# A change to a kernel

A Trainium2 kernel in Tile. Each change is traced through the code before it is run; then its result is given, and at the end why.

## The inputs

From the reference program:

~~~python
D_MODEL = 1024
BATCH = 1
SEQ = 1024
DEPTH = 1
CHUNK = 64
N_MIXERS = 2
EXPAND = 2
D_INNER = EXPAND * D_MODEL
SC_WIDTH = 3
SSD_HEAD_DIM = 64
SSD_HEADS = D_INNER // SSD_HEAD_DIM
SSD_GROUPS = 8
SSD_HPG = SSD_HEADS // SSD_GROUPS
SSD_STATE = 128
SSD_CONV = 4
SSD_XBC = D_INNER + 2 * SSD_GROUPS * SSD_STATE
SSD_IN = D_INNER + SSD_XBC + SSD_HEADS
N_SC_LAYERS = (DEPTH + N_MIXERS - 1) // N_MIXERS
N_SSD_LAYERS = DEPTH // N_MIXERS
EPS = 1e-6
kernel_name = "hybrid_shortconv_ssd_sandwich"
_drawn_inputs = setup_inputs
def setup_inputs(seed: int = 0) -> dict:
    key = jax.random.key(seed)
    ks = jax.random.split(key, 16)
    f32 = jnp.float32
    x = jax.random.normal(ks[0], (BATCH, SEQ, D_MODEL), f32)
    pre_norm = 1.0 + 0.02 * jax.random.normal(ks[1], (DEPTH, D_MODEL), f32)
    post_norm = 1.0 + 0.02 * jax.random.normal(ks[2], (DEPTH, D_MODEL), f32)
    sc_w_in = jax.random.normal(ks[3], (N_SC_LAYERS, D_MODEL, 4 * D_INNER), f32) * D_MODEL ** -0.5
    sc_conv_w = jax.random.normal(ks[4], (N_SC_LAYERS, SC_WIDTH, D_INNER), f32) * SC_WIDTH ** -0.5
    sc_w_out = jax.random.normal(ks[5], (N_SC_LAYERS, D_INNER, D_MODEL), f32) * D_INNER ** -0.5
    ssd_w_in = jax.random.normal(ks[6], (N_SSD_LAYERS, D_MODEL, SSD_IN), f32) * D_MODEL ** -0.5
    ssd_conv_w = jax.random.normal(ks[7], (N_SSD_LAYERS, SSD_CONV, SSD_XBC), f32) * SSD_CONV ** -0.5
    ssd_conv_b = 0.01 * jax.random.normal(ks[8], (N_SSD_LAYERS, SSD_XBC), f32)
    dt0 = jnp.exp(jax.random.uniform(ks[9], (N_SSD_LAYERS, SSD_HEADS), f32,
                                     math.log(1e-3), math.log(1e-1)))
    ssd_dt_bias = dt0 + jnp.log(-jnp.expm1(-dt0))
    ssd_a_log = jnp.log(jax.random.uniform(ks[10], (N_SSD_LAYERS, SSD_HEADS), f32, 1.0, 16.0))
    ssd_d_skip = 1.0 + 0.1 * jax.random.normal(ks[11], (N_SSD_LAYERS, SSD_HEADS), f32)
    ssd_norm = 1.0 + 0.02 * jax.random.normal(ks[12], (N_SSD_LAYERS, D_INNER), f32)
    ssd_w_out = jax.random.normal(ks[13], (N_SSD_LAYERS, D_INNER, D_MODEL), f32) * D_INNER ** -0.5
    return {"x": x, "pre_norm": pre_norm, "post_norm": post_norm,
            "sc_w_in": sc_w_in, "sc_conv_w": sc_conv_w, "sc_w_out": sc_w_out,
            "ssd_w_in": ssd_w_in, "ssd_conv_w": ssd_conv_w, "ssd_conv_b": ssd_conv_b,
            "ssd_dt_bias": ssd_dt_bias, "ssd_a_log": ssd_a_log, "ssd_d_skip": ssd_d_skip,
            "ssd_norm": ssd_norm, "ssd_w_out": ssd_w_out}
def setup_inputs(seed=0):
    import zlib
    import numpy as np
    out = dict(_drawn_inputs(seed))
    spreads = {}
    factors = {}
    for name, (base, spread) in spreads.items():
        noise = np.random.default_rng([zlib.crc32(name.encode()), seed]).standard_normal(out[name].shape)
        drawn = base * np.exp(spread * noise) if base else spread * noise
        out[name] = __import__('jax').numpy.asarray(drawn.astype(out[name].dtype))
    for name, factor in factors.items():
        out[name] = (out[name] * factor).astype(out[name].dtype)
    return out
~~~

## The kernel

This version passes the check below.

~~~python
from contextlib import ExitStack
import concourse.bass as bass
import concourse.tile as tile
from concourse import mybir
from concourse.masks import make_identity
from concourse._compat import with_exitstack
F32 = mybir.dt.float32
F32R = mybir.dt.float32r
BF16 = mybir.dt.bfloat16
AF = mybir.ActivationFunctionType
ALU = mybir.AluOpType
EPS = 1e-6
WARM = 20
@with_exitstack
def kernel_body(
    ctx: ExitStack,
    tc: tile.TileContext,
    x: bass.AP,
    pre_norm: bass.AP,
    post_norm: bass.AP,
    w_in: bass.AP,
    conv_w: bass.AP,
    w_out: bass.AP,
    out: bass.AP,
):
    nc = tc.nc
    P = 128
    _, L, D = x.shape
    CI = w_out.shape[1]
    NT = L // P
    NK = D // P
    NC = CI // P
    HB = 512
    NE = D // HB
    TAPS = conv_w.shape[1]
    KH = NK // 2
    TH = NT // 2
    Z, BG, CG, V = 0, 1, 2, 3
    assert L == 2 * HB and D == 2 * HB and NK == NT == 8
    xf = x.rearrange("b l d -> (b l) d")
    of = out.rearrange("b l d -> (b l) d")
    wiv = w_in[0].rearrange("(k p) n -> p k n", p=P)
    wov = w_out[0].rearrange("(c p) n -> p c n", p=P)
    const = ctx.enter_context(tc.tile_pool(name="const", bufs=1))
    small = ctx.enter_context(tc.tile_pool(name="small", bufs=2))
    up = ctx.enter_context(tc.tile_pool(name="up", bufs=7))
    wp = ctx.enter_context(tc.tile_pool(name="wp", bufs=3))
    raw = ctx.enter_context(tc.tile_pool(name="raw", bufs=3))
    psum = ctx.enter_context(tc.tile_pool(name="psum", bufs=8, space=bass.MemoryType.PSUM))
    dram = ctx.enter_context(tc.tile_pool(name="dram", bufs=1, space=bass.MemoryType.DRAM))
    ctx.enter_context(tc.manual_schedule())
    def bank(name):
        return psum.tile([P, HB], F32, tag="bank", name=name)
    def flat(t):
        return t.rearrange("p a b -> p (a b)")
    ident = const.tile([P, P], F32, tag="ident", name="ident")
    eps_t = const.tile([P, 1], F32, tag="eps_t", name="eps_t")
    cw = const.tile([P, TAPS * NC], F32, tag="cw", name="cw")
    y_d = dram.tile([P, NC, L], F32, tag="y_d", name="y_d")
    def rstd_start(ss, name, n=1):
        sd = small.tile([P, n], F32, tag=f"sd{n}", name=f"sd_{name}")
        nc.scalar.activation(sd, ss, AF.Sqrt, bias=eps_t)
        return sd, ss, name, n
    def rstd_finish(started):
        sd, ss, name, n = started
        def col(tag):
            return small.tile([P, n], F32, tag=f"{tag}{n}", name=f"{tag}_{name}")
        ve, r0, r2, nt, hr, rs = (col(tag) for tag in ("ve", "r0", "r2", "nt", "hr", "rs"))
        nc.vector.tensor_scalar(ve, ss, EPS, None, op0=ALU.add)
        nc.vector.reciprocal(r0, sd)
        nc.vector.tensor_mul(r2, r0, r0)
        nc.vector.tensor_scalar(hr, r0, -0.5, None, op0=ALU.mult)
        nc.vector.tensor_mul(nt, r2, ve)
        nc.vector.scalar_tensor_tensor(rs, nt, 3.0, hr, op0=ALU.subtract, op1=ALU.mult)
        return rs
    PAIRS = [(c, tys) for c in range(NC) for tys in ((CG, V), (Z, BG))]
    raws, sums, wt = {}, {}, {}
    def fetch(p, rows=(0, 1)):
        if p >= len(PAIRS):
            return
        c, tys = PAIRS[p]
        if p not in raws:
            raws[p] = raw.tile([P, 2, NK, P], F32, tag="raw", name=f"raw_{p}")
        for n in rows:
            c0 = tys[n] * CI + c * P
            nc.sync.dma_start(raws[p][:, n], wiv[:, :, c0 : c0 + P])
    def add_s(p, part):
        if p >= len(PAIRS):
            return
        r = raws[p]
        a11, a12, a21, a22 = (flat(r[:, n, k * KH : (k + 1) * KH]) for n in (0, 1) for k in (0, 1))
        if part == 0:
            sums[p] = raw.tile([P, 4, HB], F32, tag="sum", name=f"sum_{p}", bufs=1)
        s = sums[p]
        if part == 0:
            nc.gpsimd.tensor_add(s[:, 1], a21, a22)
            nc.gpsimd.tensor_sub(s[:, 0], s[:, 1], a11)
        else:
            nc.gpsimd.tensor_sub(s[:, 2], a11, a21)
            nc.gpsimd.tensor_sub(s[:, 3], a12, s[:, 0])
    def split(src, hi, lo):
        nc.scalar.copy(hi, src)
        nc.vector.tensor_sub(lo, src, hi.bitcast(F32))
    def split_w(p, part):
        if p >= len(PAIRS):
            return
        n = 2 * HB if part < 3 else HB
        tag = "w8" if part < 3 else "w4"
        t = wp.tile([P, 2, n], F32R, tag=tag, name=f"w{part}_{p}", bufs=3 if part < 3 else 2)
        if part == 0:
            src = flat(raws[p][:, 0])
        elif part == 3:
            src = flat(raws[p][:, 1, KH:])
        else:
            src = flat(sums[p][:, 2 * (part - 1) : 2 * part])
        split(src, t[:, 0], t[:, 1])
        wt[p, part] = t
    WHERE = {"a": (0, 0), "b": (0, HB), "c": (1, 0), "e": (1, HB), "d": (2, 0), "f": (2, HB), "g": (3, 0)}
    ORDER = "abcedfg"
    UH, UL = {}, {}
    def new_u(i):
        u = up.tile([P, 2, KH, HB], F32R, tag="u", name=f"u_{i}")
        UH[i], UL[i] = u[:, 0], u[:, 1]
    for i in ORDER[:-1]:
        new_u(i)
    banks = {}
    def product(p, i, ks=None):
        part, off = WHERE[i]
        w = wt[p, part]
        which = {"b": "y", "e": "v", "f": "v"}.get(i, "x")
        first = i in "abe"
        if first and (p, which) not in banks:
            banks[p, which] = bank(f"p{which}_{p}")
        ps = banks[p, which]
        for k in range(KH) if ks is None else ks:
            hi = w[:, 0, off + k * P : off + (k + 1) * P]
            lo = w[:, 1, off + k * P : off + (k + 1) * P]
            last = k == KH - 1
            nc.tensor.matmul(ps, lo, UH[i][:, k], start=first and k == 0, stop=False, skip_group_check=True)
            nc.tensor.matmul(ps, hi, UL[i][:, k], start=False, stop=False, skip_group_check=True)
            nc.tensor.matmul(ps, hi, UH[i][:, k], start=False, stop=last, skip_group_check=True)
    sn, cvs = {}, {}
    def snap(p, i):
        t = snp.tile([P, HB], F32, tag="sn", name=f"sn{i}_{p}", bufs=5)
        nc.scalar.copy(t, banks[p, "v" if i == "e" else "x"])
        sn[p, i] = t
    def tap(c, j):
        i = j * NC + c
        return cw[:, i : i + 1]
    def after(p, i):
        c = p // 2
        x_, v_ = banks[p, "x"], banks.get((p, "v"))
        if i in "ace":
            snap(p, i)
        if i == "b":
            t = sn[p, "a"]
            nc.vector.tensor_add(t, banks[p, "y"], t)
            if p % 2:
                nc.scalar.activation(t, t, AF.Silu)
        elif i == "d":
            t = sn[p, "e"]
            nc.vector.tensor_add(t, x_, t)
            if p % 2:
                nc.gpsimd.tensor_mul(t, t, cvs[c][:, HB:])
        elif i == "f":
            t = sn[p, "c"]
            nc.vector.tensor_add(t, v_, t)
            if p % 2:
                nc.scalar.activation(t, t, AF.Silu)
                nc.gpsimd.tensor_mul(cvs[c][:, HB:], t, sn[p, "e"])
            else:
                nc.gpsimd.tensor_mul(gpad[:, TAPS - 1 + HB :], t, sn[p, "e"])
        elif i == "g":
            if p % 2:
                cv = cvs[c][:, :HB]
                nc.vector.tensor_mul(cv, x_, cv)
                nc.vector.tensor_mul(cv, cv, sn[p, "a"])
                nc.sync.dma_start(y_d[:, c], cvs.pop(c))
            else:
                nc.vector.tensor_mul(gpad[:, TAPS - 1 : TAPS - 1 + HB], x_, sn[p, "a"])
                conv(c)
    idle = small.tile([P, P], F32, tag="idle", name="idle", bufs=1)
    nc.vector.memset(idle, 0.0)
    nc.gpsimd.memset(eps_t, EPS)
    make_identity(nc, ident)
    warm = small.tile([P, 1], F32, tag="sd1", name="warm")
    nc.scalar.activation(warm, eps_t, AF.Sqrt)
    mixed = ExitStack()
    snp = mixed.enter_context(tc.tile_pool(name="snp", bufs=1, reuse_waits="tile"))
    head = ExitStack()
    hp = head.enter_context(tc.tile_pool(name="head", bufs=1, reuse_waits="tile"))
    xa = hp.tile([P, TH, D], F32, tag="xa", name="xa")
    xb = up.tile([P, TH, D], F32, tag="u", name="xb")
    xs = [xa[:, t] for t in range(TH)] + [xb[:, t] for t in range(TH)]
    rows = wp.tile([P, 2, P], F32, tag="w4", name="rows", bufs=2)
    grow, cw_rows = rows[:NK, 0], rows[: TAPS * NC, 1]
    junk = wp.tile([P, D], F32, tag="w4", name="junk", bufs=2)
    sq = small.tile([P, NT], F32, tag="sq", name="sq", bufs=1)
    gcol = small.tile([P, NK], F32, tag="gcol", name="gcol", bufs=1)
    def load_x(t):
        nc.sync.dma_start(xs[t], xf[t * P : (t + 1) * P, :])
    load_x(0)
    nc.sync.dma_start(grow, pre_norm.rearrange("a (k p) -> (a k) p", p=P))
    for t in range(1, TH):
        load_x(t)
    fetch(0)
    for t in range(TH, NT):
        load_x(t)
    nc.sync.dma_start(cw_rows, conv_w[0].rearrange("t (c p) -> (t c) p", p=P))
    fetch(1)
    fetch(2)
    pw = bank("pw")
    for _ in range(WARM):
        nc.tensor.matmul(pw[:, :P], idle, idle, start=True, stop=True)
    pg = bank("pg")
    nc.tensor.transpose(pg[:, :NK], grow, ident[:NK, :NK])
    nc.vector.tensor_copy(gcol, pg[:, :NK])
    def square(t):
        nc.scalar.activation(junk, xs[t], AF.Square, scale=D ** -0.5, accum_out=sq[:, t : t + 1])
    def root(ts):
        return rstd_start(sq[:, ts[0] : ts[-1] + 1], f"pre{ts[0]}", len(ts))
    def col(half, k):
        return half[:, :, k * P : (k + 1) * P]
    def by_tile(a):
        return a.rearrange("p (t l) -> p t l", t=TH)
    pk = {}
    def high(i, kk, src, scale):
        nc.scalar.activation(UH[i][:, kk], src, AF.Copy, scale=scale)
    def low(i, kk, src, scale):
        nc.vector.scalar_tensor_tensor(
            UL[i][:, kk], src, scale, UH[i][:, kk].bitcast(F32), op0=ALU.mult, op1=ALU.subtract
        )
    def keep(k, scalar):
        g = gcol[:, k : k + 1]
        if scalar:
            nc.scalar.activation(col(xa, k), by_tile(pk[k]), AF.Copy, scale=g)
        else:
            nc.vector.tensor_scalar(col(xa, k), by_tile(pk[k]), g, None, op0=ALU.mult)
    def turn(k, t):
        if k not in pk:
            pk[k] = bank(f"pk_{k}")
        nc.tensor.transpose(pk[k][:, t * P : (t + 1) * P], xs[t][:, k * P : (k + 1) * P], ident)
    plain_w = {}
    def split_plain(p, n):
        if (p, n) == (1, 1):
            t = raw.tile([P, 2, D], F32R, tag="sum", name=f"wn{n}_{p}", bufs=1)
        else:
            t = wp.tile([P, 2, D], F32R, tag="w8", name=f"wn{n}_{p}", bufs=3)
        split(flat(raws[p][:, n]), t[:, 0], t[:, 1])
        plain_w[p, n] = t
    def plain(p, n, half, part):
        i = "abef"[2 * half + part]
        if (p, n, half) not in banks:
            banks[p, n, half] = bank(f"pp_{p}_{n}_{half}")
        ps, w = banks[p, n, half], plain_w[p, n]
        for kk in range(KH):
            k = part * KH + kk
            hi, lo = (w[:, h, k * P : (k + 1) * P] for h in (0, 1))
            nc.tensor.matmul(ps, lo, UH[i][:, kk], start=part == 0 and kk == 0, stop=False, skip_group_check=True)
            nc.tensor.matmul(ps, hi, UL[i][:, kk], start=False, stop=False, skip_group_check=True)
            nc.tensor.matmul(ps, hi, UH[i][:, kk], start=False, stop=kk == KH - 1, skip_group_check=True)
    def plain_snap(p, n):
        t = snp.tile([P, HB], F32, tag="sn", name=f"sp{n}_{p}", bufs=5)
        nc.scalar.copy(t, banks[p, n, 0])
        sn[p, n] = t
    def plain_add(p, n):
        nc.vector.tensor_add(sn[p, n], banks[p, n, 1], sn[p, n])
    for t in range(TH):
        square(t)
        rs = rstd_finish(root([t]))
        nc.vector.tensor_scalar(xs[t], xs[t], rs, None, op0=ALU.mult)
        for k in range(NK - 1):
            turn(k, t)
    split_plain(0, 0)
    def high_k(k):
        high("ab"[k // KH], k % KH, pk[k], gcol[:, k : k + 1])
    def low_k(k):
        low("ab"[k // KH], k % KH, pk[k], gcol[:, k : k + 1])
    high_k(0)
    low_k(0)
    keep(0, True)
    for k in (1, 2, 3):
        high_k(k)
        low_k(k)
        if k == 2:
            keep(1, False)
    split_plain(0, 1)
    plain(0, 0, 0, 0)
    for t in range(TH):
        turn(NK - 1, t)
    plain(0, 1, 0, 0)
    square(TH)
    for k in range(KH, NK):
        high_k(k)
        low_k(k)
        if k == 4:
            keep(2, False)
        if k == 5:
            square(TH + 1)
            keep(3, False)
        if k == 6:
            keep(4, True)
            keep(5, False)
        if k == 7:
            square(TH + 2)
            keep(6, True)
            keep(7, False)
    plain_snap(0, 0)
    plain_snap(0, 1)
    plain(0, 0, 0, 1)
    plain(0, 1, 0, 1)
    square(TH + 3)
    started = root(list(range(TH, NT)))
    rs = rstd_finish(started)
    dg = small.tile([P, TH, P], F32, tag="dg", name="dg", bufs=1)
    for t in range(TH):
        nc.vector.tensor_scalar(dg[:, t], ident, rs[:, t : t + 1], None, op0=ALU.mult)
    for n in (0, 1):
        split_plain(1, n)
    def turn2(kk):
        both = []
        for k in (kk, kk + KH):
            pt = bank(f"pt_{k}")
            for t in range(TH):
                nc.tensor.matmul(
                    pt[:, t * P : (t + 1) * P], xb[:, t, k * P : (k + 1) * P], dg[:, t], start=True, stop=True,
                    skip_group_check=True,
                )
            both.append(pt)
        return both
    def second(kk, p12, p22):
        t1, t2, b11 = col(xb, kk), col(xb, kk + KH), col(xa, kk)
        g1, g2 = gcol[:, kk : kk + 1], gcol[:, kk + KH : kk + KH + 1]
        nc.vector.scalar_tensor_tensor(t1, by_tile(p12), g1, b11, op0=ALU.mult, op1=ALU.subtract)
        high("f", kk, p22, g2)
        nc.vector.scalar_tensor_tensor(t2, by_tile(p22), g2, t1, op0=ALU.mult, op1=ALU.subtract)
        nc.scalar.copy(by_tile(UH["e"][:, kk]), t1)
        low("f", kk, p22, g2)
        nc.vector.tensor_sub(by_tile(UL["e"][:, kk]), t1, by_tile(UH["e"][:, kk]).bitcast(F32))
    for kk, (n, part) in enumerate(((0, 0), (1, 0), (0, 1), (1, 1))):
        plain(1, n, 0, part)
        ptk = turn2(kk)
        if part == 0:
            plain_snap(1, n)
        second(kk, *ptk)
    def cols4(half, q, j):
        ks = slice((q * KH + 2 * j) * P, (q * KH + 2 * j + 2) * P)
        return half[:, :, ks].rearrange("p t (k l) -> p k t l", k=2)
    def t_split(i, half, q):
        for j in range(2):
            hi, lo = (u[i][:, 2 * j : 2 * j + 2].rearrange("p k (t l) -> p k t l", t=TH) for u in (UH, UL))
            src = cols4(half, q, j)
            nc.scalar.copy(hi, src)
            nc.vector.tensor_sub(lo, src, hi.bitcast(F32))
    def t_sub(q):
        for j in range(2):
            b, t2 = cols4(xa, q, j), cols4(xb, 1, j)
            if q == 0:
                nc.gpsimd.tensor_sub(b, t2, b)
            else:
                nc.gpsimd.tensor_sub(b, b, t2)
    for n in (0, 1):
        for part in (0, 1):
            plain(1, n, 1, part)
    t_sub(0)
    t_split("c", xb, 1)
    t_sub(1)
    t_split("d", xa, 0)
    new_u("g")
    t_split("g", xa, 1)
    plain_add(1, 0)
    plain_add(1, 1)
    pc = bank("pcw")
    nc.tensor.transpose(pc[:, : TAPS * NC], cw_rows, ident[: TAPS * NC, : TAPS * NC])
    nc.scalar.copy(cw, pc[:, : TAPS * NC])
    head.close()
    tmp = mixed.enter_context(tc.tile_pool(name="tmp", bufs=1, reuse_waits="tile"))
    gpad = tmp.tile([P, TAPS - 1 + L], F32, tag="gpad", name="gpad")
    nc.vector.memset(gpad[:, : TAPS - 1], 0.0)
    fetch(3)
    fetch(4)
    add_s(2, 0)
    split_w(2, 0)
    for n in (0, 1):
        for part in (0, 1):
            plain(0, n, 1, part)
    add_s(2, 1)
    split_w(2, 3)
    plain_add(0, 0)
    plain_add(0, 1)
    def conv(c):
        cv = tmp.tile([P, L], F32, tag="cv", name=f"cv_{c}", bufs=2)
        nc.scalar.activation(cv, gpad[:, :L], AF.Copy, scale=tap(c, 0))
        for j in range(1, TAPS):
            nc.vector.scalar_tensor_tensor(
                cv, gpad[:, j : j + L], tap(c, j), cv, op0=ALU.mult, op1=ALU.add
            )
        cvs[c] = cv
    cg0 = snp.tile([P, HB], F32, tag="sn", name="cg0", bufs=5)
    nc.scalar.copy(cg0, banks[0, 0, 0])
    nc.vector.tensor_mul(gpad[:, TAPS - 1 : TAPS - 1 + HB], banks[0, 1, 0], cg0)
    nc.vector.tensor_mul(gpad[:, TAPS - 1 + HB :], sn[0, 0], sn[0, 1])
    split_w(2, 1)
    conv(0)
    z0 = snp.tile([P, HB], F32, tag="sn", name="z0", bufs=5)
    nc.scalar.activation(z0, banks[1, 0, 0], AF.Silu)
    nc.scalar.activation(sn[1, 0], sn[1, 0], AF.Silu)
    nc.vector.tensor_mul(cvs[0][:, :HB], banks[1, 1, 0], cvs[0][:, :HB])
    nc.vector.tensor_mul(cvs[0][:, :HB], cvs[0][:, :HB], z0)
    nc.vector.tensor_mul(cvs[0][:, HB:], cvs[0][:, HB:], sn[1, 1])
    nc.vector.tensor_mul(cvs[0][:, HB:], cvs[0][:, HB:], sn[1, 0])
    nc.sync.dma_start(y_d[:, 0], cvs.pop(0))
    split_w(2, 2)
    wos, yts, wraws, yraws = {}, {}, {}, {}
    most, last = slice(0, NC - 1), slice(NC - 1, NC)
    def split_wo(j):
        r = wraws.pop(j)
        if j < 6:
            t = up.tile([P, 2, 2, D], F32R, tag="u", name=f"wo_{j}")
            ts = [t[:, 0], t[:, 1]]
        else:
            ts = []
            for n in range(2):
                pool, tag = (wp, "w8") if 2 * j + n == 12 else (p2, "wo")
                ts.append(pool.tile([P, 2, D], F32R, tag=tag, name=f"wo_{j}_{n}", bufs=3))
        for n in range(2):
            split(r[:, n], ts[n][:, 0], ts[n][:, 1])
            wos[2 * j + n] = ts[n]
    def fetch_wo(j):
        wraws[j] = raw.tile([P, 2, D], F32, tag="raw", name=f"wor_{j}")
        nc.sync.dma_start(wraws[j], wov[:, 2 * j : 2 * j + 2])
    def fetch_y(t, cs):
        if t not in yraws:
            tag, n = ("raw", 3) if t == 0 else ("sum", 1)
            yraws[t] = raw.tile([P, NC, P], F32, tag=tag, name=f"yr_{t}", bufs=n)
        nc.sync.dma_start(yraws[t][:, cs], y_d[:, cs, t * P : (t + 1) * P])
    def split_y(t, cs):
        if t not in yts:
            if t % 3 == 0:
                u = up.tile([P, 2, NC, P], F32R, tag="u", name=f"y_{t}")
                yts[t] = u[:, 0], u[:, 1]
            else:
                pool, tag = ((wp, "w8"), (raw, "raw"))[t % 3 - 1]
                yts[t] = [pool.tile([P, NC, P], F32R, tag=tag, name=f"y{h}_{t}", bufs=3) for h in "hl"]
        hi, lo = yts[t]
        split(yraws[t][:, cs], hi[:, cs], lo[:, cs])
    END = len(PAIRS) - 1
    for p in range(2, len(PAIRS)):
        for i in ORDER:
            product(p, i)
            after(p, i)
            q = p + 1
            if i == "a" and p < END:
                add_s(q, 0)
                if p + 3 <= END:
                    fetch(p + 3)
                elif p == END - 2:
                    fetch_wo(0)
            if p == END:
                if i == "a":
                    fetch_wo(1)
                    fetch_y(1, most)
                elif i == "b":
                    split_y(0, most)
                elif i == "c":
                    split_wo(0)
                    fetch_wo(2)
                elif i == "e":
                    split_wo(1)
                    fetch_wo(3)
                elif i == "d":
                    split_y(1, most)
                elif i == "f":
                    split_wo(2)
                    fetch_wo(4)
            elif i == "b":
                split_w(q, 0)
                add_s(q, 1)
            elif i == "e":
                split_w(q, 1)
                if p == END - 1:
                    fetch_y(0, most)
            elif i == "f":
                split_w(q, 2)
            elif i == "g":
                split_w(q, 3)
    mixed.close()
    p2 = ctx.enter_context(tc.tile_pool(name="p2", bufs=1, reuse_waits="tile"))
    gpost = wp.tile([P, D], F32, tag="w4", name="gpost", bufs=2)
    nc.sync.dma_start(gpost, post_norm.broadcast_to([P, D]))
    for t in (0, 1):
        fetch_y(t, last)
    split_wo(3)
    fetch_wo(5)
    split_wo(4)
    fetch_wo(6)
    for t in (0, 1):
        split_y(t, last)
    fetch_wo(7)
    for j in range(5, NC // 2):
        split_wo(j)
    xr = raw.tile([P, 2, D], F32, tag="raw", name="xr")
    ot = wp.tile([P, NE, HB], F32, tag="w4", name="ot", bufs=2)
    pss = {}
    every = slice(0, NC)
    def out_banks(t):
        pss[t] = [bank(f"po_{t}_{e}") for e in range(NE)]
    def out_mm(t, c):
        hi, lo = yts[t]
        wo = wos[c]
        for e, ps in enumerate(pss[t]):
            es = slice(e * HB, (e + 1) * HB)
            nc.tensor.matmul(ps, lo[:, c], wo[:, 0, es], start=c == 0, stop=False)
            nc.tensor.matmul(ps, hi[:, c], wo[:, 1, es], start=False, stop=False)
            nc.tensor.matmul(ps, hi[:, c], wo[:, 0, es], start=False, stop=c == NC - 1)
    def load_res(t):
        nc.sync.dma_start(xr[:, t % 2], xf[t * P : (t + 1) * P, :])
    def finish(t):
        so = small.tile([P, NE], F32, tag="so", name=f"so_{t}")
        for e, ps in enumerate(pss[t]):
            jk = p2.tile([P, HB], BF16, tag="jk", name=f"jk_{t}_{e}")
            nc.scalar.activation(jk, ps, AF.Square, scale=D ** -0.5, accum_out=so[:, e : e + 1])
        ss = small.tile([P, 1], F32, tag="ss", name=f"ss_{t}")
        nc.vector.tensor_add(ss, so[:, 0:1], so[:, 1:2])
        rs = rstd_finish(rstd_start(ss, f"post{t}"))
        for e, ps in enumerate(pss[t]):
            es = slice(e * HB, (e + 1) * HB)
            r = xr[:, t % 2, es]
            nc.vector.scalar_tensor_tensor(ot[:, e], ps, rs, gpost[:, es], op0=ALU.mult, op1=ALU.mult)
            if t < NT - 1:
                nc.gpsimd.tensor_add(r, ot[:, e], r)
            else:
                nc.vector.tensor_add(r, ot[:, e], r)
            nc.sync.dma_start(of[t * P : (t + 1) * P, es], r)
    load_res(0)
    load_res(1)
    fetch_y(2, every)
    split_y(2, every)
    fetch_y(3, every)
    out_banks(0)
    out_banks(1)
    for c in range(NC):
        for t in (0, 1):
            out_mm(t, c)
    for t in (0, 1):
        finish(t)
    for t in range(2, NT):
        load_res(t)
        out_banks(t)
        for c in range(NC):
            out_mm(t, c)
        if t + 1 < NT:
            split_y(t + 1, every)
            if t + 2 < NT:
                fetch_y(t + 2, every)
        finish(t)
_INS = ["x", "pre_norm", "post_norm", "sc_w_in", "sc_conv_w", "sc_w_out"]
def kernel(**inputs):
    import numpy as np
    import concourse.bacc as bacc
    from concourse.bass_utils import run_bass_kernel_spmd
    nc = bacc.Bacc("TRN2", target_bir_lowering=False, num_devices=1)
    arrays, args = {}, []
    for name in _INS:
        a = np.ascontiguousarray(inputs[name])
        arrays[f"in_{name}"] = a
        args.append(
            nc.dram_tensor(f"in_{name}", a.shape, mybir.dt.from_np(a.dtype), kind="ExternalInput").ap()
        )
    shape = arrays["in_x"].shape
    args.append(nc.dram_tensor("out_0", shape, F32, kind="ExternalOutput").ap())
    with tile.TileContext(nc) as tc:
        kernel_body(tc, *args)
    r = run_bass_kernel_spmd(nc, [arrays], core_ids=[0])
    return r.results[0]["out_0"]
~~~

## The check

Each version is built for the chip and then run in the instruction-level simulator with its race detector on. The run must end, and the outputs must be finite and agree with the reference within bounds. A version can fail by a data race, a semaphore race, a deadlock, NaN or inf, wrong values, a read of memory that it has not written, or a refusal by the build. The simulator fills memory that was never written with NaN and refuses most reads of bytes that still belong to an earlier tile. Tile gives a tile its slot at its first write; tiles of one tag take their slots in the order in which the code first writes them, while other ready work may be reordered; a deadlock over slots is found when the kernel is built.

## Change 1, to the kernel above

~~~diff
--- before.py
+++ after.py
@@ -10,7 +10,7 @@
 AF = mybir.ActivationFunctionType
 ALU = mybir.AluOpType
 EPS = 1e-6
-WARM = 20
+WARM = 14
 @with_exitstack
 def kernel_body(
     ctx: ExitStack,
@@ -190,13 +190,15 @@
     head = ExitStack()
     hp = head.enter_context(tc.tile_pool(name="head", bufs=1, reuse_waits="tile"))
     xa = hp.tile([P, TH, D], F32, tag="xa", name="xa")
+    bt = flat(xa).rearrange("p (q k l) -> p q k l", q=2, k=KH)
     xb = up.tile([P, TH, D], F32, tag="u", name="xb")
     xs = [xa[:, t] for t in range(TH)] + [xb[:, t] for t in range(TH)]
-    rows = wp.tile([P, 2, P], F32, tag="w4", name="rows", bufs=2)
+    rows = wp.tile([P, 2 + TH, P], F32, tag="w4", name="rows", bufs=2)
     grow, cw_rows = rows[:NK, 0], rows[: TAPS * NC, 1]
     junk = wp.tile([P, D], F32, tag="w4", name="junk", bufs=2)
     sq = small.tile([P, NT], F32, tag="sq", name="sq", bufs=1)
     gcol = small.tile([P, NK], F32, tag="gcol", name="gcol", bufs=1)
+    dg = [rows[:, 2:], small.tile([P, TH, P], F32, tag="dg", name="dg", bufs=1)]
     def load_x(t):
         nc.sync.dma_start(xs[t], xf[t * P : (t + 1) * P, :])
     load_x(0)
@@ -206,48 +208,54 @@
     fetch(0)
     for t in range(TH, NT):
         load_x(t)
+    fetch(1)
     nc.sync.dma_start(cw_rows, conv_w[0].rearrange("t (c p) -> (t c) p", p=P))
-    fetch(1)
     fetch(2)
     pw = bank("pw")
-    for _ in range(WARM):
-        nc.tensor.matmul(pw[:, :P], idle, idle, start=True, stop=True)
-    pg = bank("pg")
-    nc.tensor.transpose(pg[:, :NK], grow, ident[:NK, :NK])
-    nc.vector.tensor_copy(gcol, pg[:, :NK])
+    def stir(n):
+        for _ in range(n):
+            nc.tensor.matmul(pw[:, :P], idle, idle, start=True, stop=True, skip_group_check=True)
     def square(t):
         nc.scalar.activation(junk, xs[t], AF.Square, scale=D ** -0.5, accum_out=sq[:, t : t + 1])
-    def root(ts):
-        return rstd_start(sq[:, ts[0] : ts[-1] + 1], f"pre{ts[0]}", len(ts))
-    def col(half, k):
-        return half[:, :, k * P : (k + 1) * P]
+    def square_v(t):
+        nc.vector.scalar_tensor_tensor(
+            flat(UL["e"][:, :2]), xs[t], 1.0 / D, xs[t], op0=ALU.mult, op1=ALU.mult, accum_out=sq[:, t : t + 1]
+        )
+    def diag(ts):
+        rs = rstd_finish(rstd_start(sq[:, ts[0] : ts[-1] + 1], f"pre{ts[0]}", len(ts)))
+        for j, t in enumerate(ts):
+            nc.vector.tensor_scalar(dg[t // TH][:, t % TH], ident, rs[:, j : j + 1], None, op0=ALU.mult)
+    pk = {}
+    def turn(k, t):
+        if (k, t // TH) not in pk:
+            pk[k, t // TH] = bank(f"pk_{k}_{t // TH}")
+        q = t % TH
+        nc.tensor.matmul(
+            pk[k, t // TH][:, q * P : (q + 1) * P], xs[t][:, k * P : (k + 1) * P], dg[t // TH][:, q],
+            start=True, stop=True, skip_group_check=True,
+        )
+    def col(k):
+        return xb[:, :, k * P : (k + 1) * P]
     def by_tile(a):
         return a.rearrange("p (t l) -> p t l", t=TH)
-    pk = {}
-    def high(i, kk, src, scale):
-        nc.scalar.activation(UH[i][:, kk], src, AF.Copy, scale=scale)
-    def low(i, kk, src, scale):
+    def high(i, kk, src, k):
+        nc.scalar.activation(UH[i][:, kk], src, AF.Copy, scale=gcol[:, k : k + 1])
+    def low(i, kk, src, k):
         nc.vector.scalar_tensor_tensor(
-            UL[i][:, kk], src, scale, UH[i][:, kk].bitcast(F32), op0=ALU.mult, op1=ALU.subtract
+            UL[i][:, kk], src, gcol[:, k : k + 1], UH[i][:, kk].bitcast(F32), op0=ALU.mult, op1=ALU.subtract
         )
-    def keep(k, scalar):
-        g = gcol[:, k : k + 1]
-        if scalar:
-            nc.scalar.activation(col(xa, k), by_tile(pk[k]), AF.Copy, scale=g)
+    plain_w = {}
+    def tile_plain(p, n):
+        if (p, n) == (1, 1):
+            plain_w[p, n] = raw.tile([P, 2, D], F32R, tag="sum", name=f"wn{n}_{p}", bufs=1)
         else:
-            nc.vector.tensor_scalar(col(xa, k), by_tile(pk[k]), g, None, op0=ALU.mult)
-    def turn(k, t):
-        if k not in pk:
-            pk[k] = bank(f"pk_{k}")
-        nc.tensor.transpose(pk[k][:, t * P : (t + 1) * P], xs[t][:, k * P : (k + 1) * P], ident)
-    plain_w = {}
-    def split_plain(p, n):
-        if (p, n) == (1, 1):
-            t = raw.tile([P, 2, D], F32R, tag="sum", name=f"wn{n}_{p}", bufs=1)
-        else:
-            t = wp.tile([P, 2, D], F32R, tag="w8", name=f"wn{n}_{p}", bufs=3)
-        split(flat(raws[p][:, n]), t[:, 0], t[:, 1])
-        plain_w[p, n] = t
+            plain_w[p, n] = wp.tile([P, 2, D], F32R, tag="w8", name=f"wn{n}_{p}", bufs=3)
+    def high_plain(p, n):
+        tile_plain(p, n)
+        nc.scalar.copy(plain_w[p, n][:, 0], flat(raws[p][:, n]))
+    def low_plain(p, n):
+        t = plain_w[p, n]
+        nc.vector.tensor_sub(t[:, 1], flat(raws[p][:, n]), t[:, 0].bitcast(F32))
     def plain(p, n, half, part):
         i = "abef"[2 * half + part]
         if (p, n, half) not in banks:
@@ -256,120 +264,115 @@
         for kk in range(KH):
             k = part * KH + kk
             hi, lo = (w[:, h, k * P : (k + 1) * P] for h in (0, 1))
-            nc.tensor.matmul(ps, lo, UH[i][:, kk], start=part == 0 and kk == 0, stop=False, skip_group_check=True)
+            nc.tensor.matmul(ps, hi, UH[i][:, kk], start=part == 0 and kk == 0, stop=False, skip_group_check=True)
             nc.tensor.matmul(ps, hi, UL[i][:, kk], start=False, stop=False, skip_group_check=True)
-            nc.tensor.matmul(ps, hi, UH[i][:, kk], start=False, stop=kk == KH - 1, skip_group_check=True)
+            nc.tensor.matmul(ps, lo, UH[i][:, kk], start=False, stop=kk == KH - 1, skip_group_check=True)
     def plain_snap(p, n):
         t = snp.tile([P, HB], F32, tag="sn", name=f"sp{n}_{p}", bufs=5)
         nc.scalar.copy(t, banks[p, n, 0])
         sn[p, n] = t
     def plain_add(p, n):
         nc.vector.tensor_add(sn[p, n], banks[p, n, 1], sn[p, n])
+    def rebuild(q):
+        for j in range(2):
+            ks = slice(2 * j, 2 * j + 2)
+            i = "ab"[q]
+            nc.vector.tensor_add(bt[:, q, ks], UH[i][:, ks].bitcast(F32), UL[i][:, ks].bitcast(F32))
+    stir(WARM)
     for t in range(TH):
         square(t)
-        rs = rstd_finish(root([t]))
-        nc.vector.tensor_scalar(xs[t], xs[t], rs, None, op0=ALU.mult)
+        diag([t])
         for k in range(NK - 1):
             turn(k, t)
-    split_plain(0, 0)
-    def high_k(k):
-        high("ab"[k // KH], k % KH, pk[k], gcol[:, k : k + 1])
-    def low_k(k):
-        low("ab"[k // KH], k % KH, pk[k], gcol[:, k : k + 1])
-    high_k(0)
-    low_k(0)
-    keep(0, True)
+        if t == 0:
+            pg = pw[:, P : P + NK]
+            nc.tensor.transpose(pg, grow, ident[:NK, :NK])
+            nc.vector.tensor_copy(gcol, pg)
+        stir(6)
+    high_plain(0, 0)
+    def read_k(k):
+        i, kk = "ab"[k // KH], k % KH
+        high(i, kk, pk[k, 0], k)
+        low(i, kk, pk[k, 0], k)
+    read_k(0)
+    low_plain(0, 0)
     for k in (1, 2, 3):
-        high_k(k)
-        low_k(k)
-        if k == 2:
-            keep(1, False)
-    split_plain(0, 1)
+        read_k(k)
+    high_plain(0, 1)
+    low_plain(0, 1)
     plain(0, 0, 0, 0)
     for t in range(TH):
         turn(NK - 1, t)
+    read_k(4)
+    plain_snap(0, 0)
     plain(0, 1, 0, 0)
-    square(TH)
-    for k in range(KH, NK):
-        high_k(k)
-        low_k(k)
-        if k == 4:
-            keep(2, False)
-        if k == 5:
-            square(TH + 1)
-            keep(3, False)
-        if k == 6:
-            keep(4, True)
-            keep(5, False)
-        if k == 7:
-            square(TH + 2)
-            keep(6, True)
-            keep(7, False)
-    plain_snap(0, 0)
+    for k in (5, 6, 7):
+        read_k(k)
     plain_snap(0, 1)
     plain(0, 0, 0, 1)
     plain(0, 1, 0, 1)
-    square(TH + 3)
-    started = root(list(range(TH, NT)))
-    rs = rstd_finish(started)
-    dg = small.tile([P, TH, P], F32, tag="dg", name="dg", bufs=1)
-    for t in range(TH):
-        nc.vector.tensor_scalar(dg[:, t], ident, rs[:, t : t + 1], None, op0=ALU.mult)
+    square(TH)
+    square_v(TH + 1)
+    square(TH + 2)
+    square_v(TH + 3)
+    diag(list(range(TH, NT)))
     for n in (0, 1):
-        split_plain(1, n)
+        high_plain(1, n)
+        low_plain(1, n)
+    rebuild(0)
     def turn2(kk):
-        both = []
         for k in (kk, kk + KH):
-            pt = bank(f"pt_{k}")
-            for t in range(TH):
-                nc.tensor.matmul(
-                    pt[:, t * P : (t + 1) * P], xb[:, t, k * P : (k + 1) * P], dg[:, t], start=True, stop=True,
-                    skip_group_check=True,
-                )
-            both.append(pt)
-        return both
-    def second(kk, p12, p22):
-        t1, t2, b11 = col(xb, kk), col(xb, kk + KH), col(xa, kk)
+            for t in range(TH, NT):
+                turn(k, t)
+    def second(kk):
+        t1, t2 = col(kk), col(kk + KH)
+        p12, p22 = pk[kk, 1], pk[kk + KH, 1]
         g1, g2 = gcol[:, kk : kk + 1], gcol[:, kk + KH : kk + KH + 1]
-        nc.vector.scalar_tensor_tensor(t1, by_tile(p12), g1, b11, op0=ALU.mult, op1=ALU.subtract)
-        high("f", kk, p22, g2)
+        nc.vector.scalar_tensor_tensor(t1, by_tile(p12), g1, by_tile(bt[:, 0, kk]), op0=ALU.mult, op1=ALU.subtract)
+        high("f", kk, p22, kk + KH)
         nc.vector.scalar_tensor_tensor(t2, by_tile(p22), g2, t1, op0=ALU.mult, op1=ALU.subtract)
         nc.scalar.copy(by_tile(UH["e"][:, kk]), t1)
-        low("f", kk, p22, g2)
+        low("f", kk, p22, kk + KH)
         nc.vector.tensor_sub(by_tile(UL["e"][:, kk]), t1, by_tile(UH["e"][:, kk]).bitcast(F32))
+    turn2(0)
     for kk, (n, part) in enumerate(((0, 0), (1, 0), (0, 1), (1, 1))):
+        second(kk)
         plain(1, n, 0, part)
-        ptk = turn2(kk)
+        if kk + 1 < KH:
+            turn2(kk + 1)
         if part == 0:
             plain_snap(1, n)
-        second(kk, *ptk)
-    def cols4(half, q, j):
+    def cols4(q, j):
         ks = slice((q * KH + 2 * j) * P, (q * KH + 2 * j + 2) * P)
-        return half[:, :, ks].rearrange("p t (k l) -> p k t l", k=2)
-    def t_split(i, half, q):
+        return xb[:, :, ks].rearrange("p t (k l) -> p k t l", k=2)
+    def halves(a, j):
+        return a[:, 2 * j : 2 * j + 2].rearrange("p k (t l) -> p k t l", t=TH)
+    def t_split(i, src):
         for j in range(2):
-            hi, lo = (u[i][:, 2 * j : 2 * j + 2].rearrange("p k (t l) -> p k t l", t=TH) for u in (UH, UL))
-            src = cols4(half, q, j)
-            nc.scalar.copy(hi, src)
-            nc.vector.tensor_sub(lo, src, hi.bitcast(F32))
+            hi, lo = (halves(u[i], j) for u in (UH, UL))
+            nc.scalar.copy(hi, src(j))
+            nc.vector.tensor_sub(lo, src(j), hi.bitcast(F32))
     def t_sub(q):
         for j in range(2):
-            b, t2 = cols4(xa, q, j), cols4(xb, 1, j)
+            b, t2 = halves(bt[:, q], j), cols4(1, j)
             if q == 0:
-                nc.gpsimd.tensor_sub(b, t2, b)
+                nc.vector.tensor_sub(b, t2, b)
             else:
-                nc.gpsimd.tensor_sub(b, b, t2)
+                nc.vector.tensor_sub(b, b, t2)
     for n in (0, 1):
         for part in (0, 1):
             plain(1, n, 1, part)
+    t_split("c", lambda j: cols4(1, j))
     t_sub(0)
-    t_split("c", xb, 1)
+    t_split("d", lambda j: halves(bt[:, 0], j))
+    plain_add(1, 0)
+    rebuild(1)
+    plain_add(1, 1)
     t_sub(1)
-    t_split("d", xa, 0)
     new_u("g")
-    t_split("g", xa, 1)
-    plain_add(1, 0)
-    plain_add(1, 1)
+    add_s(2, 0)
+    split_w(2, 0)
+    t_split("g", lambda j: halves(bt[:, 1], j))
     pc = bank("pcw")
     nc.tensor.transpose(pc[:, : TAPS * NC], cw_rows, ident[: TAPS * NC, : TAPS * NC])
     nc.scalar.copy(cw, pc[:, : TAPS * NC])
@@ -379,13 +382,13 @@
     nc.vector.memset(gpad[:, : TAPS - 1], 0.0)
     fetch(3)
     fetch(4)
-    add_s(2, 0)
-    split_w(2, 0)
     for n in (0, 1):
         for part in (0, 1):
             plain(0, n, 1, part)
     add_s(2, 1)
     split_w(2, 3)
+    split_w(2, 1)
+    split_w(2, 2)
     plain_add(0, 0)
     plain_add(0, 1)
     def conv(c):
@@ -396,21 +399,24 @@
                 cv, gpad[:, j : j + L], tap(c, j), cv, op0=ALU.mult, op1=ALU.add
             )
         cvs[c] = cv
-    cg0 = snp.tile([P, HB], F32, tag="sn", name="cg0", bufs=5)
-    nc.scalar.copy(cg0, banks[0, 0, 0])
-    nc.vector.tensor_mul(gpad[:, TAPS - 1 : TAPS - 1 + HB], banks[0, 1, 0], cg0)
-    nc.vector.tensor_mul(gpad[:, TAPS - 1 + HB :], sn[0, 0], sn[0, 1])
-    split_w(2, 1)
-    conv(0)
-    z0 = snp.tile([P, HB], F32, tag="sn", name="z0", bufs=5)
-    nc.scalar.activation(z0, banks[1, 0, 0], AF.Silu)
-    nc.scalar.activation(sn[1, 0], sn[1, 0], AF.Silu)
-    nc.vector.tensor_mul(cvs[0][:, :HB], banks[1, 1, 0], cvs[0][:, :HB])
-    nc.vector.tensor_mul(cvs[0][:, :HB], cvs[0][:, :HB], z0)
-    nc.vector.tensor_mul(cvs[0][:, HB:], cvs[0][:, HB:], sn[1, 1])
-    nc.vector.tensor_mul(cvs[0][:, HB:], cvs[0][:, HB:], sn[1, 0])
-    nc.sync.dma_start(y_d[:, 0], cvs.pop(0))
-    split_w(2, 2)
+    def first_chunk(i):
+        if i == "b":
+            cg0 = snp.tile([P, HB], F32, tag="sn", name="cg0", bufs=5)
+            nc.scalar.copy(cg0, banks[0, 0, 0])
+            nc.vector.tensor_mul(gpad[:, TAPS - 1 : TAPS - 1 + HB], banks[0, 1, 0], cg0)
+            nc.vector.tensor_mul(gpad[:, TAPS - 1 + HB :], sn[0, 0], sn[0, 1])
+        elif i == "c":
+            conv(0)
+        elif i == "e":
+            z0 = snp.tile([P, HB], F32, tag="sn", name="z0", bufs=5)
+            nc.scalar.activation(z0, banks[1, 0, 0], AF.Silu)
+            nc.scalar.activation(sn[1, 0], sn[1, 0], AF.Silu)
+            cv = cvs.pop(0)
+            nc.vector.tensor_mul(cv[:, :HB], banks[1, 1, 0], cv[:, :HB])
+            nc.vector.tensor_mul(cv[:, :HB], cv[:, :HB], z0)
+            nc.gpsimd.tensor_mul(cv[:, HB:], cv[:, HB:], sn[1, 1])
+            nc.gpsimd.tensor_mul(cv[:, HB:], cv[:, HB:], sn[1, 0])
+            nc.sync.dma_start(y_d[:, 0], cv)
     wos, yts, wraws, yraws = {}, {}, {}, {}
     most, last = slice(0, NC - 1), slice(NC - 1, NC)
     def split_wo(j):
@@ -449,6 +455,8 @@
         for i in ORDER:
             product(p, i)
             after(p, i)
+            if p == 2:
+                first_chunk(i)
             q = p + 1
             if i == "a" and p < END:
                 add_s(q, 0)
~~~

### Trace

**Step 1. The hunks.**
- `WARM` goes from 20 to 14.
- `bt` is a view of `xa`. `rows` grows to `[P, 6, P]` (tag "w4"), and `dg` becomes a list of `rows[:, 2:]` and a `small` tile.
- `fetch(1)` moves ahead of the `cw_rows` DMA. `stir` writes `pw`, and `pg` becomes `pw[:, P : P + NK]`.
- `square_v`, `diag`, `turn` and `rebuild` replace normalising `xs` in place, the transposes and `keep`.
- The first phase is reordered over banks `pk_k_0`, `pk_k_1` and `pp_*`.
- `t_sub` moves to the Vector engine. `add_s(2, 0)` and `split_w(2, 0)` move earlier; `split_w(2, 1)` and `split_w(2, 2)` are grouped.
- The work on chunk 0 becomes `first_chunk(i)`, called inside the main loop at `p == 2`, after `product` and `after`. It touches tag "sn", `gpad`, `cvs[0]` and the `pp` banks.

**Step 2. `rows` and `dg`.** `rows` takes 6·128·4 = 3072 bytes, and `junk` already makes "w4" 4096 bytes, so there is no growth. `grow` is index 0, `cw_rows` index 1 and `dg[0]` indices 2 to 5, all disjoint. For t = 0, `diag([0])` writes `dg[0][:, 0]` before `turn(k, 0)` reads it; for t = 3 the index is 3. For `diag([4..7])` the target is `dg[1][:, 0..3]`. These reads have writers.

**Step 3. The arithmetic of `turn`.** `xs[t][:, k cols]` is stationary and the diagonal moving, so the result is features by tokens, scaled by rs. Each write has `start=True` on its own 128 columns. Later starts clear bits, not data, as the Trainium skill's PSUM page states, and nothing accumulates in a `pk` bank. `gcol` is copied at t == 0, before any `high`. The values match the old ones.

**Step 4. Banks in the first phase.** `pw` and `pk_0_0` to `pk_6_0` make eight. `pp_0_0_0` then needs one: the last `stir(6)` ends `pw` earlier in the code. `pk_7_0` follows `read_k(0)`, which ends `pk_0_0`. `pp_0_1_0` follows `read_k(1..3)`. In the `kk` loop four `pp` banks and two `pk` pairs at most are named, and `second(kk)` ends a pair before the pair after next is written. That fits.

**Step 5. Does the snapshot still hold only part 0?** `plain_snap(0, 0)` follows `plain(0, 0, 0, 0)` and precedes `plain(0, 0, 0, 1)`; `plain_snap(0, 1)` precedes `plain(0, 1, 0, 1)`. Yes. In `plain`, the hi·UH matmul now comes first and carries `start`, with lo·UH last and carrying `stop`. It is the same sum.

**Step 6. `square_v`, `rebuild`, `bt`.** `square_v` writes 1024 elements of `UL["e"]`, later overwritten by `second` before any matmul reads them. Its two inputs are the same tile, so they share a start quadrant. `rebuild(0)` writes the bytes of `xa` tiles 0 and 1 after `turn(7, t)`; `bt[:, 0]` is hi + lo of "a", that is B11. `t_sub(0)` yields t2 − B11 and `t_sub(1)` yields B21 − t2, as before. Tag "u" holds xb, a, b, e, f, c, d; "g" is first written after `t_sub(1)`, the last read of `xb`. Seven slots are enough.

**Step 7. "w8" and "sum".** `sum_2` follows the last read of `plain_w[1, 1]` by `plain(1, 1, 1, 1)`. `w0_2` can take the slot of `plain_w[1, 0]`, whose reads are all earlier. `w1_2` and `w2_2` now come after `plain(0, n, 1, part)`, which ends the other two. Three slots serve three tiles.

**Step 8. Banks at `p == 2`.** `pp_0_0_0`, `pp_0_1_0`, `pp_1_0_0` and `pp_1_1_0` are still live, plus `px_2` and `py_2`: six. At "e", with the first two ended, `pv_2` joins. There is no shortage.

**Step 9. Tag "sn", five slots.** What is live when `cg0` is first written?
- Before the loop, `plain_snap` created `sn[0, 0]`, `sn[0, 1]`, `sn[1, 0]` and `sn[1, 1]`: four. All are read again in `first_chunk`, so none ends before the loop.
- At `p = 2`, i = "a", `after` runs `if i in "ace": snap(p, i)`, which writes `sn[2, "a"]`: five. Its last read is at "g", in `nc.vector.tensor_mul(gpad[:, TAPS - 1 : TAPS - 1 + HB], x_, sn[p, "a"])`.
- At i = "b", `first_chunk` writes `cg0` with `nc.scalar.copy(cg0, banks[0, 0, 0])`: a sixth tile in a tag of `bufs=5`.

In the old code, `cg0` was written before the loop, as the fifth.

**Step 10. Can a slot free itself before `cg0`?**
- `sn[0, 0]` and `sn[0, 1]` end at `nc.vector.tensor_mul(gpad[:, TAPS - 1 + HB :], sn[0, 0], sn[0, 1])`. On the Vector queue this stands behind `nc.vector.tensor_mul(gpad[...], banks[0, 1, 0], cg0)`, which needs `cg0`.
- `sn[1, 0]` and `sn[1, 1]` end at "e", on GpSimd, through `cv`. `cv` comes from `conv(0)` at "c", which reads all of `gpad`, so it also depends on `cg0`.
- `sn[2, "a"]` ends at "g", which overwrites `gpad` after `conv(0)`, so it depends on `cg0` too.

Thus the ScalarE copy waits for a slot. Four of the five slots depend on `cg0` by data. The other release depends on it by Vector queue order, and that engine is strict FIFO by the Trainium skill's TensorE page. The cycle closes.

**Step 11. Could reordering break it?** Only by putting the independent multiply of `sn[0, 0]` and `sn[0, 1]` ahead of the one that reads `cg0`. The body opens with `ctx.enter_context(tc.manual_schedule())`, which points to the written order per engine. What it permits in detail is not printed, and this is the one uncertainty.

**Step 12. The rest of `first_chunk`.** At "e", `z0` would meet `sn[1, 0]`, `sn[1, 1]` and `sn[2, a/c/e]`: five live again. Here the first GpSimd multiply could free `sn[1, 1]` without `z0`, if a slot may wait on a later instruction. That is a second tight place, behind the first. `gpad` itself is safe: `after(2, "f")` and `after(2, "g")` write it after `conv(0)`.

**Step 13. Weighing.** Arithmetic, banks and the other tags close. The sixth "sn" tile at `p = 2`, i = "b" does not, in written order. The forecast is a slot deadlock, most likely found while the kernel is built; a pass would need the scheduler to lift the second `gpad` multiply over the first.

Verdict before the run: it deadlocks (chance of passing: 14 in 100).

### Result

The version deadlocked.

~~~text
DeadlockException: Deadlock detected!
Tile cg0_687 (needed by I-688, InstTensorCopy from kernel.py::405) is waiting for a slot of tag 'sn' of pool 'snp' (bufs=5); all of that tag's slots are held by sna_2_665, sp0_0_302, sp0_1_418, sp1_0_323, sp1_1_449.
If the tiles on a line above must be live at the same time, raise bufs= for their tag or give some of them another tag.
  line 580, in kernel: with tile.TileContext(nc) as tc:
~~~

## Trying a fix

Steps 9 and 10 found this: `cg0_687` is the sixth tile of tag 'sn' with `bufs=5`, and the holders are `sna_2_665` and the four `sp` tiles. Step 12's tight place at `z0` is a sixth tile as well, though there the first GpSimd multiply could free `sn[1, 1]` without `z0`; the patch puts reads that free slots ahead of both writes.

~~~diff
--- before.py
+++ after.py
@@ -402,19 +402,19 @@
     def first_chunk(i):
         if i == "b":
+            nc.vector.tensor_mul(gpad[:, TAPS - 1 + HB :], sn[0, 0], sn[0, 1])
             cg0 = snp.tile([P, HB], F32, tag="sn", name="cg0", bufs=5)
             nc.scalar.copy(cg0, banks[0, 0, 0])
             nc.vector.tensor_mul(gpad[:, TAPS - 1 : TAPS - 1 + HB], banks[0, 1, 0], cg0)
-            nc.vector.tensor_mul(gpad[:, TAPS - 1 + HB :], sn[0, 0], sn[0, 1])
         elif i == "c":
             conv(0)
         elif i == "e":
+            cv = cvs.pop(0)
+            nc.scalar.activation(sn[1, 0], sn[1, 0], AF.Silu)
+            nc.gpsimd.tensor_mul(cv[:, HB:], cv[:, HB:], sn[1, 1])
+            nc.gpsimd.tensor_mul(cv[:, HB:], cv[:, HB:], sn[1, 0])
             z0 = snp.tile([P, HB], F32, tag="sn", name="z0", bufs=5)
             nc.scalar.activation(z0, banks[1, 0, 0], AF.Silu)
-            nc.scalar.activation(sn[1, 0], sn[1, 0], AF.Silu)
-            cv = cvs.pop(0)
             nc.vector.tensor_mul(cv[:, :HB], banks[1, 1, 0], cv[:, :HB])
             nc.vector.tensor_mul(cv[:, :HB], cv[:, :HB], z0)
-            nc.gpsimd.tensor_mul(cv[:, HB:], cv[:, HB:], sn[1, 1])
-            nc.gpsimd.tensor_mul(cv[:, HB:], cv[:, HB:], sn[1, 0])
             nc.sync.dma_start(y_d[:, 0], cv)
     wos, yts, wraws, yraws = {}, {}, {}, {}
~~~

The multiply of `sn[0, 0]` and `sn[0, 1]` needs nothing from `cg0`, so it frees two slots first. At "e", five are live until the GpSimd multiplies end `sn[1, 1]` and `sn[1, 0]`; neither needs `z0`. The count stays at five, no space is added, and the written bytes and their values are unchanged. The remaining risk is a hidden fault of banks, another tag or the reordered first phase. Chance of passing: 86 in 100.

The patched version passed the check.

The run confirms that moving the reads that end tiles ahead of `cg0` and `z0` clears the deadlock in the check; the patched version was not run on a chip. The patch cures the fault with five slots. No run tested the hunk at "e" alone, so its need is not proven.

## Why change 1 failed

The rule that decides the case is in the check's text: a tile gets its slot at its first write, and tiles of one tag are first written in code order. Before the change, `cg0` was the fifth "sn" tile, and the multiply that ends `sn[0, 0]` and `sn[0, 1]` stood before the loop's first `snap`, so five slots were enough.

On a chip. The build stops while the instructions are being ordered, so no program exists and nothing reaches a chip.

The trace in hindsight. The forecast was right, and steps 9 and 10 decided it. Step 10 is false in its count, "Four of the five slots depend on `cg0` by data. The other release": three do (`sn[1, 0]`, `sn[1, 1]`, `sn[2, "a"]`), and two, `sn[0, 0]` and `sn[0, 1]`, hang on Vector order. Step 11 left open whether the second `gpad` multiply could be lifted over the first; the result shows it was not. Step 12's second tight place, `z0`, was not reached by the failing run; the patched version mends both places at once, so whether `z0` alone would have deadlocked stays untested.

To carry over. When a block that ends tiles is moved past new first writes of the same tag, recount the live tiles at each first write against `bufs`, and check whether each holder's last read needs the waiting tile, by data or by order on its engine.
